# Two transformer layers with four attention branches, then a gated second stage

A Trainium2 kernel in Tile, and a series of changes to it. Each change is traced through the code, then its result is given.

`first` runs two layers: `layer` walks the letters of `ORDER` through latent, window, selected and forgetting attention, and `ffn` follows. `second` then runs pair attention, pooling and gates, and its output tiles `mg` feed the last projection. Weights stream by DMA into `raw` tiles and are split into F32R halves `whi` and `wlo`, and `mm3` adds three of the four half products in PSUM. ScalarE evaluates activations and copies, VectorE and GpSimd do the elementwise work, and TensorE does matmuls and transposes. Tile orders conflicting accesses, with semaphores except between two TensorE instructions, which get queue order only, and hands out the slots of each tag as earlier tiles are released.

## The inputs

The reference program's inputs, by name, type and shape:

~~~text
x: float32 [1, 512, 1024]
norm1: float32 [2, 1024]
w_in: float32 [2, 1024, 2764]
mla_q_norm: float32 [2, 256]
mla_kv_norm: float32 [2, 128]
mla_w_uq: float32 [2, 256, 384]
mla_w_ukv: float32 [2, 128, 512]
swa_sinks: float32 [2, 4]
fox_b_f: float32 [2, 4]
w_out: float32 [2, 1024, 1024]
norm2: float32 [2, 1024]
w_up: float32 [2, 1024, 4096]
w_down: float32 [2, 4096, 1024]
final_norm: float32 [1024]
c_2: float32 [1, 1024]
norm_g_2: float32 [1, 1024]
w_ada_2: float32 [1, 1024, 3072]
b_ada_2: float32 [1, 3072]
w_in_2: float32 [1, 1024, 8192]
pool_w_2: float32 [1, 4, 128, 128]
pool_scale_2: float32 [1, 512]
w_attn_br_2: float32 [1, 512, 1024]
w_pool_br_2: float32 [1, 512, 1024]
w_out_2: float32 [1, 1024, 1024]
rel_bias_2: float32 [32, 24]
final_g_2: float32 [1024]
~~~

## The kernel

This version passes the check below. Parts that the changes do not touch are left out, as marked.

~~~python
import math
from contextlib import ExitStack
import numpy as np
import concourse.bass as bass
import concourse.tile as tile
from concourse import mybir
from concourse._compat import with_exitstack
from concourse.masks import make_identity
F32 = mybir.dt.float32
F32R = mybir.dt.float32r
AF = mybir.ActivationFunctionType
ALU = mybir.AluOpType
PSUM = bass.MemoryType.PSUM
DRAM = bass.MemoryType.DRAM
P = 128
S = 512
NB = S // P
D = 1024
KD = D // P
DFF = 4096
HALF = 512
NEG = -1.0e30
TAKEN = -3.0e38
EPS = 1e-6
TOPK = 128
SEGS, MIXES, PBUFS, PTS, VS = 4, 5, 2, 2, 4
QKS, V2S, PB2, B2S, GATES, PT2 = 6, 3, 2, 7, 4, 3
AHEAD, RAWS, HIS, TMPS, HALVES = 2, 2, 4, 3, 4
FIRST, KZS = 3, 2
ORDER = "LI123AZVPDCBadcb"
BANKS = {"acc": 2, "tq": 1, "tp": 2, "sc": 2, "pv": 1}
HEADS2 = ((0, 0), (0, 1), (1, 0), (1, 1), (2, 0), (2, 1), (1, 2), (2, 2), (0, 2))
FULL = ((0,), (1, 3), (2,))
BAND = ((0, 2), (1, 3))
A_Q, A_KV, A_KR = 0, 256, 384
B_Q, B_K, B_V = 416, 672, 800
C_Q, C_K, C_V = 928, 1184, 1440
C_I, C_W = 1696, 1984
D_Q, D_K, D_V, D_F = 1992, 2248, 2504, 2760
IN_W = 2764
I_N = D_Q - C_I
QKV2, Z2, U2, ZP2, GA2, GP2 = 0, 4608, 5120, 5632, 6144, 7168
def f(ap):
    return ap.bitcast(F32)
def halves(ap):
    return ap[:, :HALF], ap[:, HALF:]
class Kern:
    def __init__(self, ctx, tc, t):
# ... lines 49 to 51 left out
        E = ctx.enter_context
        self.const = E(tc.tile_pool(name="const", bufs=1))
        self.xp = E(tc.tile_pool(name="xp", bufs=1))
        self.hp = E(tc.tile_pool(name="hp", bufs=1))
        self.wp = E(tc.tile_pool(name="wp", bufs=1))
        self.tmp = E(tc.tile_pool(name="tmp", bufs=1))
        self.small = E(tc.tile_pool(name="small", bufs=1))
        self.dram = E(tc.tile_pool(name="dram", bufs=1, space=DRAM))
        self.ps = E(tc.tile_pool(name="ps", bufs=2, space=PSUM))
        c = self.const
        nc.scalar.preload_act_table_set("natural_log_exp_and_others")
        self.ident = c.tile([P, P], F32, tag="ident", name="ident")
        make_identity(nc, self.ident)
        self.x = self.xp.tile([P, NB, D], F32, tag="x", name="x")
        self.plan, self.sent, self.made, self.used = [], 0, 0, 0
        self.raws, self.prepped = {}, {}
        self.whole = set()
        self.turns = 0
        self.lo_engine = nc.vector
    def load_x(self):
        for b in range(NB):
            self.nc.sync.dma_start(self.x[:, b], self.t["x"][0, b * P : (b + 1) * P, :])
            if b == 0:
                g = self.row(self.t["norm1"][0])
                for _ in range(RAWS):
                    self.send()
        return g
    def name(self, s):
        self.n += 1
        return f"{s}_{self.n}"
    def psum(self, tag, cols=HALF):
        return self.ps.tile([P, cols], F32, tag=tag, name=self.name(tag), bufs=BANKS[tag])
    def scratch(self):
        return self.tmp.tile([P, D], F32, tag="tmp", name=self.name("tmp"), bufs=TMPS)
    def half(self):
        return self.tmp.tile([P, S], F32, tag="t2", name=self.name("t2"), bufs=HALVES)
    def stat(self, cols=16):
        return self.small.tile([P, 16], F32, tag="st", name=self.name("st"), bufs=11)[:, :cols]
    def astat(self):
        return self.small.tile([P, NB], F32, tag="sa", name=self.name("sa"), bufs=16)
    def chunk(self, ap):
        return ap.rearrange("(k p) c -> p k c", p=P)
    def send(self):
        ap = self.plan[self.sent]
        kt, cols = ap.shape[1], ap.shape[2]
        raw = self.wp.tile([P, 1024], F32, tag="raw", name=self.name("raw"), bufs=RAWS)
# ... lines 98 to 101 left out
    def make(self):
# ... lines 103 to 113 left out
        hi = self.wp.tile([P, 1024], F32R, tag="whi", name=self.name("whi"), bufs=HIS)[:, :m]
        lo = self.wp.tile([P, 1024], F32R, tag="wlo", name=self.name("wlo"), bufs=HIS)[:, :m]
# ... lines 116 to 120 left out
    def weights(self, count=1):
        while self.made < min(len(self.plan), self.used + count + AHEAD):
            self.make()
        got = [self.prepped.pop(self.used + i) for i in range(count)]
        self.used += count
        return got
    def mm3(self, out, lhsT, rhs, first, last):
        mm = self.nc.tensor.matmul
        mm(out, lhsT[0], rhs[0], start=first, stop=False)
        mm(out, lhsT[0], rhs[1], start=False, stop=False)
        mm(out, lhsT[1], rhs[0], start=False, stop=last)
    def split(self, hi, lo, src, scale=None):
        if scale is None:
            self.nc.scalar.activation(hi, src, AF.Copy)
            self.nc.vector.tensor_tensor(lo, src, f(hi), ALU.subtract)
        else:
            self.nc.scalar.activation(hi, src, AF.Copy, scale=scale)
            self.nc.vector.scalar_tensor_tensor(lo, src, scale, f(hi), ALU.mult, ALU.subtract)
    def token_proj(self, hT, chunks, blk, cols):
        out = self.psum("acc")[:, :cols]
        kts = [(c, k) for c in chunks for k in range(c[0].shape[1])]
        for n, (c, k) in enumerate(kts):
            tok = slice(blk * P, (blk + 1) * P)
            self.mm3(
                out,
                (hT[0][:, n, tok], hT[1][:, n, tok]),
                (c[0][:, k], c[1][:, k]),
                n == 0,
                n == len(kts) - 1,
            )
        return out
    def feature_proj(self, hT, chunk, at, tag="acc"):
        out = self.psum(tag)
        kt = chunk[0].shape[1]
# ... lines 155 to 163 left out
    def rstd(self, ss, width):
        v = self.stat(ss.shape[1])
        self.nc.vector.tensor_scalar(v, ss, 1.0 / width, EPS, ALU.mult, ALU.add)
        return self.rsqrt(v)
    def rsqrt(self, v):
        nc = self.nc
        n = v.shape[1]
        y, a = self.stat(n), self.stat(n)
        nc.scalar.activation(a, v, AF.Ln)
        nc.scalar.activation(y, a, AF.Exp, scale=-0.5)
        if n == 1:
            nc.vector.tensor_scalar(a, y, y, v, ALU.mult, ALU.mult)
            nc.vector.tensor_scalar(a, a, -0.5, 1.5, ALU.mult, ALU.add)
            nc.vector.tensor_scalar(y, y, a, None, ALU.mult)
            return y
        nc.vector.tensor_tensor(a, y, y, ALU.mult)
        nc.vector.tensor_tensor(a, a, v, ALU.mult)
        nc.vector.tensor_scalar(a, a, -0.5, 1.5, ALU.mult, ALU.add)
        nc.vector.tensor_tensor(y, y, a, ALU.mult)
        return y
    def squares(self, dump, src, ms):
        self.nc.scalar.activation(dump, src, AF.Square, scale=D ** -0.5, accum_out=ms)
    def row(self, ap):
        r = self.scratch()
        self.nc.sync.dma_start(r, ap.partition_broadcast(P))
        return r
    def new_hT(self):
        return (
            self.hp.tile([P, KD, S], F32R, tag="hTh", name=self.name("hTh")),
            self.hp.tile([P, KD, S], F32R, tag="hTl", name=self.name("hTl")),
        )
    def norm_to_hT(self, g):
        nc = self.nc
        hT = self.new_hT()
        def block(b):
            h, ms = self.scratch(), self.stat(2)
            for q in range(2):
                cs = slice(q * HALF, (q + 1) * HALF)
                self.squares(h[:, cs], self.x[:, b, cs], ms[:, q : q + 1])
            v = self.stat(1)
            nc.vector.tensor_scalar(v, ms[:, 0:1], ms[:, 1:2], EPS, ALU.add, ALU.add)
            r = self.rsqrt(v)
            for q in range(2):
                cs = slice(q * HALF, (q + 1) * HALF)
                nc.vector.scalar_tensor_tensor(h[:, cs], self.x[:, b, cs], r, g[:, cs], ALU.mult, ALU.mult)
            self.turn(hT, h, b)
        return hT, block
    def turn_bank(self):
        self.turns += 1
        return self.psum(("tp", "tq", "tp")[self.turns % 3])
    def turn(self, hT, h, b):
        for q in range(2):
            pt = self.turn_bank()
            for k in range(4):
                at = (q * 4 + k) * P
                self.nc.tensor.transpose(pt[:, k * P : (k + 1) * P], h[:, at : at + P], self.ident)
            o = [t[:, q * 4 : q * 4 + 4, b * P : (b + 1) * P] for t in hT]
            self.split(o[0], o[1], pt.rearrange("p (k c) -> p k c", k=4))
    def rope(self, dst, src, tab, b):
        nc = self.nc
        H, d = src.shape[1], src.shape[2]
# ... lines 225 to 233 left out
    def seg(self):
        return tuple(
            self.att.tile([P, 4, S], F32R, tag="seg", name=self.name("seg"), bufs=SEGS) for _ in range(2)
        )
    def new_v(self):
        return self.att.tile([P, NB, 2, 2, 64], F32R, tag="v", name=self.name("v"), bufs=self.vbufs)
    def put_v(self, v, b, src):
        self.split(v[:, b, :, 0], v[:, b, :, 1], src)
    def pv(self, out, v, x, j, th, first, last):
        mm = self.nc.tensor.matmul
# ... lines 244 to 249 left out
    def softmax(self, hd):
        nc = self.nc
        spans = hd["spans"] = hd["spans"]() if callable(hd["spans"]) else hd["spans"]
        offs, tot = [], 0
        for k0, n, _ in spans:
            offs.append(tot)
            tot += n
        pb = self.att.tile([P, 1280], F32, tag="p", name=self.name("p"), bufs=PBUFS)
        hd["p"], hd["at"] = pb, offs
        mx, sm, nm, rc = (self.astat() for _ in range(4))
        for i, (k0, n, mask) in enumerate(spans):
            sc = self.psum("sc")[:, :n]
            tok = slice(i * P, (i + 1) * P)
            self.mm3(
                sc, tuple(a[:, tok] for a in hd["q"]), tuple(a[:, k0 : k0 + n] for a in hd["k"]), True, True
            )
            if callable(mask):
                mask = mask(i, n)
            nc.vector.tensor_tensor_reduce(
                out=pb[:, offs[i] : offs[i] + n], in0=sc, in1=mask, scale=1.0, scalar=TAKEN,
                op0=ALU.add, op1=ALU.max, accum_out=mx[:, i : i + 1],
            )
        if hd.get("sink") is not None:
            nc.vector.tensor_scalar(nm, mx, hd["sink"], -1.0, ALU.max, ALU.mult)
        else:
            nc.vector.tensor_scalar(nm, mx, -hd["scale"], None, ALU.mult)
        for i, (k0, n, _) in enumerate(spans):
            s = pb[:, offs[i] : offs[i] + n]
            nc.scalar.activation(
                s, s, AF.Exp, bias=nm[:, i : i + 1], scale=hd["scale"], accum_out=sm[:, i : i + 1]
            )
        if hd.get("sink") is not None:
            es = self.astat()
            nc.scalar.activation(es, nm, AF.Exp, bias=hd["sink"])
            nc.vector.tensor_tensor(sm, sm, es, ALU.add)
        nc.vector.reciprocal(rc, sm)
        for i, (k0, n, _) in enumerate(spans):
            s = pb[:, offs[i] : offs[i] + n]
            nc.scalar.activation(s, s, AF.Copy, scale=rc[:, i : i + 1])
    def new_pt(self):
        return self.att.tile([P, 2, S], F32R, tag="pt", name=self.name("pt"), bufs=self.pts)
# ... lines 291 to 324 left out
    def total(self, pv, rows):
        o = self.att.tile([P, S], F32, tag="total", name=self.name("total"), bufs=1)
        self.nc.scalar.copy(o[0:64], pv[64:128])
        self.nc.vector.tensor_tensor(o[rows], pv[0:64], o[0:64], ALU.add)
        return o[rows]
    def mix(self):
        return self.att.tile([P, 2, S], F32R, tag="mix", name=self.name("mix"), bufs=MIXES)
    def w_out(self, mixes, tags=("acc",)):
        cs = self.weights(2)
        for b in range(NB):
            tok = slice(b * P, (b + 1) * P)
            for half, c in enumerate(cs):
                out = self.psum(tags[b % len(tags)])
                for n, m in enumerate(mixes):
                    self.mm3(
                        out, (m[:, 0, tok], m[:, 1, tok]), (c[0][:, n], c[1][:, n]), n == 0,
                        n == len(mixes) - 1,
                    )
                xs = self.x[:, b, half * HALF : (half + 1) * HALF]
                self.nc.vector.tensor_tensor(xs, out, xs, ALU.add)
# ... lines 345 to 348 left out
        def tok(a, z, kt):
            for k in range(0, KD, kt):
                plan.append(ch(w_in[k * P : min(k + kt, KD) * P, a:z]))
# ... lines 352 to 396 left out
    def consts_first(self):
        nc, c, t = self.nc, self.fc, self.t
        def load(name, shape, src):
            o = c.tile(shape, F32, tag=name, name=name)
            nc.sync.dma_start(o, src)
            return o
# ... lines 403 to 408 left out
        self.ones = c.tile([P, P], F32, tag="ones", name="ones")
        nc.vector.memset(self.ones, 1.0)
    def indexer(self, l, hT):
        nc = self.nc
        chunks = self.weights(3)
        kst = self.att.tile([P, S], F32R, tag="nrow", name=self.name("kst"), bufs=1)
        acc = self.att.tile([P, 256 + 384 + 512], F32, tag="dsa", name=self.name("dsa"), bufs=1)
# ... lines 416 to 421 left out
        def rotate(b):
            pj = self.token_proj(hT, chunks, b, I_N)
            if b:
                r = self.att.tile([P, 320], F32, tag="ir", name=self.name("ir"), bufs=3)[:, :I_N]
# ... lines 426 to 442 left out
    def index_scores(self, b):
# ... lines 444 to 450 left out
        qst = self.att.tile([P, 8, P], F32R, tag="pt", name=self.name("qst"), bufs=self.pts)
# ... lines 452 to 458 left out
        for h in range(8):
            sc = self.psum("sc")[:, :n]
            nc.tensor.matmul(sc, qst[:, h], kst[:, :n], start=True, stop=True)
            e = self.att.tile([P, S], F32, tag="bias", name=self.name("rel"), bufs=2)[:, :n]
# ... lines 463 to 472 left out
    def topk(self, b):
# ... lines 474 to 477 left out
        for _ in range(TOPK // 8):
            m8 = self.small.tile([P, 8], F32, tag="m8", name=self.name("m8"), bufs=2)
# ... lines 480 to 482 left out
        self.tc.cur_priority = at
    def roped(self, hT, ch, sg, at, take=None):
        nc = self.nc
        step = 2 if take else 1
# ... lines 487 to 496 left out
        def turn(b, r):
            pt = self.psum("tq")[:, :256]
            for c in range(2):
                nc.tensor.transpose(pt[:, c * P : (c + 1) * P], r[:, c * P : (c + 1) * P], self.ident)
            o = [t[:, at : at + 2, b * P : (b + 1) * P] for t in sg]
            self.split(o[0], o[1], pt.rearrange("p (m c) -> p m c", m=2))
        self.lagged(rotate, turn)
    def layer(self, l, hT, block):
        mixed = {}
        for what in ORDER:
# ... lines 507 to 510 left out
            elif what in "123":
                self.index_scores(int(what))
                self.topk(int(what))
            elif what == "A":
                self.lat += (self.weights(2),)
                mixed["a"] = [self.latent_pair(0)]
            elif what == "Z":
                mixed["a"].append(self.latent_pair(1))
            elif what == "B":
                mixed["b"] = self.window(l, hT)
            elif what == "C":
                mixed["c"] = self.selected(l, hT)
            elif what == "P":
                self.gated_keys(l, hT)
            elif what == "D":
                mixed["d"] = self.forgetting()
            elif what == "V":
                self.gated_values(l, hT)
            else:
                if what == ORDER[-1]:
                    self.lo_engine = self.nc.vector
                self.w_out(mixed[what], ("acc", "sc") if what == ORDER[-1] else ("acc",))
    def latent_inputs(self, l, hT, block):
        nc, t = self.nc, self.t
        for b in range(NB):
            block(b)
        ch = self.weights(4)
        g = self.half()[:, :384]
        nc.sync.dma_start(g[:, 0:256], t["mla_q_norm"][l].partition_broadcast(P))
        nc.sync.dma_start(g[:, 256:384], t["mla_kv_norm"][l].partition_broadcast(P))
        cT = [self.mix() for _ in range(3)]
        kr = self.att.tile([P, NB, 32], F32, tag="kr", name=self.name("kr"), bufs=1)
        ss = self.stat(2 * NB).rearrange("p (b k) -> p b k", b=NB)
        hs = [self.scratch() for _ in range(2)]
        part = (slice(0, 256), slice(256, 384))
        at = lambda b: hs[b // 2][:, b % 2 * 512 : b % 2 * 512 + 384]
        for b in range(NB):
            pj = self.token_proj(hT, ch, b, 416)
            c = at(b)
            nc.scalar.activation(c, pj[:, 0:384], AF.Copy)
            self.rope(kr[:, b].unsqueeze(1), pj[:, 384:416].unsqueeze(1), self.rope32, b)
            e = self.half()
            for k, cs in enumerate(part):
                nc.scalar.activation(e[:, cs], c[:, cs], AF.Square, accum_out=ss[:, b, k : k + 1])
        nc.vector.tensor_scalar(ss[:, :, 1], ss[:, :, 1], 2.0, None, ALU.mult)
        r = self.rstd(ss.rearrange("p b k -> p (b k)"), 256)
        for b in range(NB):
            c = at(b)
            for k, cs in enumerate(part):
                nc.vector.scalar_tensor_tensor(
                    c[:, cs], c[:, cs], r[:, 2 * b + k : 2 * b + k + 1], g[:, cs], ALU.mult, ALU.mult
                )
            pt = self.turn_bank()[:, :384]
            for k in range(3):
                nc.tensor.transpose(pt[:, k * P : (k + 1) * P], c[:, k * P : (k + 1) * P], self.ident)
            tok = slice(b * P, (b + 1) * P)
            for k in range(3):
                self.split(cT[k][:, 0, tok], cT[k][:, 1, tok], pt[:, k * P : (k + 1) * P])
        self.lat = (cT, kr)
        self.lo_engine = nc.gpsimd
    def latent_pair(self, n):
        nc = self.nc
        cT, kr, (uq, ukv) = self.lat
        sg = self.seg()
        v = self.new_v()
        def heads(b):
            tok = slice(b * P, (b + 1) * P)
            pq = self.psum("acc")
            for k in range(2):
                self.mm3(
                    pq[:, :192], (cT[k][:, 0, tok], cT[k][:, 1, tok]),
                    tuple(w[:, k, n * 192 : (n + 1) * 192] for w in uq), k == 0, k == 1,
                )
            qk = self.half()[:, :384].rearrange("p (h c) -> p h c", c=96)
            src = pq[:, :192].rearrange("p (h c) -> p h c", c=96)
            nc.scalar.copy(qk[:, 0:2, 0:64], src[:, :, 0:64])
            self.rope(qk[:, 0:2, 64:96], src[:, :, 64:96], self.rope32, b)
            pk = self.psum("acc")
            self.mm3(
                pk[:, :256], (cT[2][:, 0, tok], cT[2][:, 1, tok]),
                tuple(w[:, 0, n * 256 : (n + 1) * 256] for w in ukv), True, True,
            )
            src = pk[:, :256].rearrange("p (h c) -> p h c", c=128)
            nc.scalar.copy(qk[:, 2:4, 0:64], src[:, :, 0:64])
            nc.gpsimd.tensor_copy(qk[:, 2:4, 64:96], kr[:, b].unsqueeze(1).to_broadcast([P, 2, 32]))
            self.put_v(v, b, src[:, :, 64:128])
            return qk
        def turn(b, qk):
            pt = self.psum("tq")
            for c in range(4):
                nc.tensor.transpose(pt[0:96, c * P : (c + 1) * P], qk[:, c], self.ident)
            o = [x[0:96, :, b * P : (b + 1) * P] for x in sg]
            self.split(o[0], o[1], pt[0:96].rearrange("p (m c) -> p m c", m=4))
        self.lagged(heads, turn)
        return self.mixed_pair([dict(
            q=tuple(x[0:96, a] for x in sg), k=tuple(x[0:96, 2 + a] for x in sg), spans=self.full_spans,
            scale=96.0 ** -0.5,
        ) for a in range(2)], v, FULL)
    def two_pairs(self, sg, vs, order, **kw):
        out = []
        for n in range(2):
            heads = []
            for a in range(2):
                rows = slice(a * 64, a * 64 + 64)
                hd = dict(q=tuple(x[rows, n] for x in sg), k=tuple(x[rows, 2 + n] for x in sg))
                hd.update({k: x(2 * n + a) if callable(x) else x for k, x in kw.items()})
                heads.append(hd)
            out.append(self.mixed_pair(heads, vs[n], order))
        return out
    def window(self, l, hT):
        nc, t = self.nc, self.t
        sink = self.att.tile([P, 4], F32, tag="sink", name=self.name("sink"), bufs=1)
# ... lines 623 to 625 left out
        def values(b, src):
            for g in range(2):
                self.put_v(vs[g], b, src[:, g * 64 : g * 64 + 64].unsqueeze(1).to_broadcast([P, 2, 64]))
# ... lines 629 to 635 left out
    def gated_values(self, l, hT):
        nc, t = self.nc, self.t
        ch = self.weights(3)
        vs = [self.new_v() for _ in range(2)]
        bf = self.att.tile([P, 4], F32, tag="bf", name=self.name("bf"), bufs=1)
        nc.sync.dma_start(bf, t["fox_b_f"][l].partition_broadcast(P))
        lf = self.att.tile([P, NB, 4], F32, tag="lf", name=self.name("lf"), bufs=1)
        cum = self.att.tile([P, NB, 4], F32, tag="cum", name=self.name("cum"), bufs=1)
        for b in range(NB):
            pj = self.token_proj(hT, ch, b, 260)
            for n in range(2):
                self.put_v(vs[n], b, pj[:, n * P : (n + 1) * P].rearrange("p (h c) -> p h c", c=64))
            nc.vector.tensor_tensor(lf[:, b], pj[:, 256:260], bf, ALU.add)
        y = lf.rearrange("p b h -> p (b h)")
        a = self.stat(16)
        nc.vector.scalar_tensor_tensor(a, y, -1.0, y, ALU.mult, ALU.max)
        nc.scalar.activation(a, a, AF.Exp, scale=-1.0)
        nc.vector.tensor_scalar(a, a, 1.0, None, ALU.add)
        nc.scalar.activation(a, a, AF.Ln)
        nc.vector.scalar_tensor_tensor(y, y, 0.0, a, ALU.min, ALU.subtract)
        pc = self.psum("tq")
        for b in range(NB):
            for k in range(b + 1):
                nc.tensor.matmul(
                    pc[:, b * 4 : b * 4 + 4], self.tri if k == b else self.ones, lf[:, k],
                    start=k == 0, stop=k == b,
                )
        nc.vector.tensor_copy(cum.rearrange("p b h -> p (b h)"), pc[:, :16])
        pt = self.psum("tq")[:16, :P]
        nc.tensor.transpose(pt, cum.rearrange("p b h -> p (b h)"), self.ident)
        rows = self.half()[:16, :P]
        nc.scalar.activation(rows, pt, AF.Copy, scale=-1.0)
        neg = self.dram.tile([16, P], F32, tag="neg", name=self.name("neg"), bufs=1)
        nc.sync.dma_start(neg, rows)
        self.gated = (vs, cum, neg)
    def gated_keys(self, l, hT):
        self.gated_seg = sg = self.seg()
        for n in range(4):
            (c,) = self.weights()
            pj = self.feature_proj(hT, c, 0)
            self.split(sg[0][:, n], sg[1][:, n], pj, 0.125 if n < 2 else None)
    def forgetting(self):
        nc = self.nc
        vs, cum, neg = self.gated
        sg = self.gated_seg
        def spans(hh):
            nrow = self.att.tile([P, S], F32, tag="nrow", name=self.name("nrow"), bufs=1)
            nc.sync.dma_start(
                nrow.rearrange("p (b c) -> p b c", b=NB),
                neg.rearrange("(b h) c -> h b c", h=4)[hh].partition_broadcast(P),
            )
            def bias(i, m):
                o = self.att.tile([P, S], F32, tag="bias", name=self.name("bias"), bufs=2)[:, :m]
                nc.vector.scalar_tensor_tensor(
                    o, nrow[:, :m], cum[:, i, hh : hh + 1], self.causal[:, S - m :], ALU.add, ALU.add
                )
                return o
            return [(0, (i + 1) * P, bias) for i in range(NB)]
        return self.two_pairs(sg, vs, FULL, spans=lambda h: lambda: spans(h), scale=1.0)
    def selected(self, l, hT):
        sg = self.seg()
        self.roped(hT, self.weights(2), sg, 0)
        self.roped(hT, self.weights(2), sg, 2)
        ch = self.weights(2)
        vs = [self.new_v() for _ in range(2)]
        for b in range(NB):
            pj = self.token_proj(hT, ch, b, 256)
            for n in range(2):
                self.put_v(vs[n], b, pj[:, n * P : (n + 1) * P].rearrange("p (h c) -> p h c", c=64))
        return self.two_pairs(sg, vs, FULL, spans=[(0, n, a) for a, n in self.dsa], scale=0.125)
    def first_tiles(self, hT, block, count):
        for b in range(2):
            block(b)
        chunks = self.weights(count)
        outs = [self.psum(("acc", "sc")[n // 2]) for n in range(count)]
        for half in range(2):
            cs = slice(half * 256, (half + 1) * 256)
            for out, c in zip(outs, chunks):
                for k in range(KD):
                    self.mm3(
                        out[:, cs], (c[0][:, k], c[1][:, k]), (hT[0][:, k, cs], hT[1][:, k, cs]),
                        k == 0, k == KD - 1,
                    )
            if half == 0:
                for b in range(2, NB):
                    block(b)
        return outs
    def ffn(self, l):
        nc = self.nc
        hT, block = self.norm_to_hT(self.row(self.t["norm2"][l]))
        for c in range(8):
            if l == 0 and c == 5:
                self.bias_tables()
            acts, ready = [], []
            for n in range(4):
                if c == 0 and n == 0:
                    ready = self.first_tiles(hT, block, 2)
                if ready:
                    pj = ready.pop(0)
                else:
                    (w,) = self.weights()
                    pj = self.feature_proj(hT, w, 0)
                a = self.fp.tile([P, 2, S], F32R, tag="act", name=self.name("act"), bufs=9)
                r = self.scratch()
                nc.scalar.activation(r[:, :S], pj, AF.Relu)
                nc.scalar.activation(a[:, 0], r[:, :S], AF.Square)
                nc.gpsimd.tensor_tensor(r[:, S:], r[:, :S], r[:, :S], ALU.mult)
                nc.vector.tensor_tensor(a[:, 1], r[:, S:], f(a[:, 0]), ALU.subtract)
                acts.append(a)
                if 4 * c + n in range(4, 28):
                    if l == 0:
# ... lines 747 to 749 left out
            def group(b, half, ws):
                out = self.psum(("acc", "sc")[b % 2])
                tok = slice(b * P, (b + 1) * P)
                for n, a in enumerate(acts):
                    w = ws[n // 2]
# ... lines 755 to 757 left out
                xs = self.x[:, b, half * HALF : (half + 1) * HALF]
                nc.vector.tensor_tensor(xs, out, xs, ALU.add)
            if c == 7:
                ws = self.weights(4)
                for b in range(NB):
                    for half in range(2):
                        group(b, half, ws[2 * half : 2 * half + 2])
# ... lines 765 to 769 left out
    def first(self):
        tc, t = self.tc, self.t
        with ExitStack() as es:
            self.fc = es.enter_context(tc.tile_pool(name="fc", bufs=1))
            g = self.load_x()
            self.consts_first()
            hT, block = self.norm_to_hT(g)
            for l in range(2):
                with ExitStack() as e2:
                    self.att = e2.enter_context(tc.tile_pool(name=f"att{l}", bufs=1))
                    self.vbufs, self.pts = VS, PTS
                    self.layer(l, hT, block)
                with ExitStack() as e2:
                    self.fp = e2.enter_context(tc.tile_pool(name=f"ffn{l}", bufs=1))
                    self.ffn(l)
                    if l == 0:
                        g = self.ffn_row(t["norm1"][1])
                        hT, block = self.norm_to_hT(g)
                    else:
                        hT, block = self.between()
                        self.ready = self.first_tiles(hT, block, FIRST)
                        self.lo_engine = self.nc.gpsimd
                        return hT
    def ffn_row(self, ap):
        r = self.fp.tile([P, D], F32, tag="row", name=self.name("row"), bufs=3)
        self.nc.sync.dma_start(r, ap.partition_broadcast(P))
        return r
    def between(self):
        nc, fp = self.nc, self.fp
        rows = [self.ffn_row(r) for r in (self.t["final_norm"], self.mod[1], self.mod[0])]
        self.v1 = self.small.tile([P, 64], F32, tag="v1", name="v1")[:, :NB]
        hT = self.new_hT()
        def block(b):
            x, h = self.x[:, b], fp.tile([P, D], F32, tag="nh", name=self.name("nh"), bufs=3)
            ms, v, v1 = self.stat(4), self.stat(1), self.v1[:, b : b + 1]
            for q in range(2):
                cs = slice(q * HALF, (q + 1) * HALF)
                self.squares(h[:, cs], x[:, cs], ms[:, q : q + 1])
                nc.vector.tensor_tensor(x[:, cs], x[:, cs], rows[0][:, cs], ALU.mult)
                self.squares(h[:, cs], x[:, cs], ms[:, 2 + q : 3 + q])
                (nc.vector if b else nc.gpsimd).tensor_tensor(h[:, cs], x[:, cs], rows[1][:, cs], ALU.mult)
            nc.vector.tensor_scalar(v1, ms[:, 0:1], ms[:, 1:2], EPS, ALU.add, ALU.add)
            nc.vector.scalar_tensor_tensor(v, v1, EPS, ms[:, 2:3], ALU.mult, ALU.add)
            nc.vector.tensor_tensor(v, v, ms[:, 3:4], ALU.add)
            r = self.rsqrt(v)
            for q in range(2):
                cs = slice(q * HALF, (q + 1) * HALF)
                nc.vector.scalar_tensor_tensor(h[:, cs], h[:, cs], r, rows[2][:, cs], ALU.mult, ALU.add)
            self.turn(hT, h, b)
        return hT, block
    def modulation(self, part, k):
        nc, t, ap = self.nc, self.t, self.fp
        (w,) = self.weights()
        if part == 0 and k == 0:
            self.mod = self.dram.tile([3, D], F32, tag="mod", name="mod")
            self.cvec = ap.tile([P, 56], F32, tag="cvec", name="cvec")[:, :KD]
            nc.sync.dma_start(self.cvec, t["c_2"][0].rearrange("(k p) -> p k", p=P))
            self.ones_r = ap.tile([P, 2], F32R, tag="ones_r", name="ones_r")
            nc.vector.memset(f(self.ones_r), 1.0)
        c = self.cvec[:, k : k + 1]
        if k == 0:
            self.ada = ap.tile([P, D], F32, tag="ada", name=f"ada{part}", bufs=1)
# ... lines 832 to 836 left out
        parts = [ap.tile([P, D], F32R, tag="ada_s", name=f"ada_s{part}_{i}", bufs=2) for i in range(2)]
        self.split(parts[0], parts[1], self.ada)
        row = ap.tile([2, D], F32, tag="ada_row", name=f"ada_row{part}", bufs=1)
        b = ap.tile([2, D], F32, tag="ada_b", name=f"ada_b{part}", bufs=1)
# ... lines 841 to 847 left out
        if part == 1:
            g = ap.tile([2, D], F32, tag="ada_b", name="ada_g", bufs=1)
# ... lines 850 to 852 left out
    def bias_tables(self):
        nc, t = self.nc, self.t
        W = 384 + 256 + 256
        self.bt = self.dram.tile([24, P, 384], F32, tag="bt", name="bt")
        with self.tc.tile_pool(name="bias", bufs=1) as bp:
            rb = bp.tile([33, 24], F32, tag="rb", name="rb")
            nc.vector.memset(rb[32:33], 1.0)
            nc.sync.dma_start(rb[0:32], t["rel_bias_2"])
            oh = bp.tile([33, W], F32, tag="oh", name="oh")
            nc.sync.dma_start(oh, t["c_buckets"])
            tb = bp.tile([24, W], F32, tag="tb", name="tb")
# ... lines 864 to 868 left out
            self.btrow = self.dram.tile([24, W], F32, tag="btrow", name="btrow")
# ... lines 870 to 885 left out
    def plan_second(self):
# ... lines 887 to 889 left out
        plan = []
        def pair(hp):
            plan.append(cols(Z2 + hp * P))
            for g, which in HEADS2:
                plan.append(cols(QKV2 + g * 1536 + which * 512 + hp * P))
# ... lines 895 to 900 left out
        pair(1)
        plan.append(ch(t["pool_w_2"][0, 0]))
        pair(2)
        pair(3)
        br = lambda name, n: ch(t[name][0][:, n * P : (n + 1) * P])
        for n in range(8 + GATES):
            if n >= GATES:
                plan.append(br("w_attn_br_2", n - GATES))
            if n < 8:
                plan += [cols(GP2 + n * P), br("w_pool_br_2", n), cols(GA2 + n * P)]
        for half in range(2):
            for k in range(4):
                plan.append(
                    ch(t["w_out_2"][0, k * 256 : (k + 1) * 256, half * HALF : (half + 1) * HALF])
                )
        return plan
    def sigmoid(self, dst, src):
        nc = self.nc
        nc.scalar.activation(dst, src, AF.Exp, scale=-1.0)
        nc.vector.tensor_scalar(dst, dst, 1.0, None, ALU.add)
        nc.vector.reciprocal(dst, dst)
    def b2(self):
        return self.att.tile([P, S], F32, tag="b2", name=self.name("b2"), bufs=B2S)
    def new_qk(self):
        return self.att.tile([P, 2, S], F32R, tag="qk", name=self.name("qk"), bufs=QKS)
    def silu(self, src):
        o, e = self.b2(), self.b2()
        self.nc.scalar.copy(o, src)
        self.sigmoid(e, o)
        self.nc.vector.tensor_tensor(o, o, e, ALU.mult)
        return o
    def head_rows(self, a):
        return slice(a * 64, a * 64 + 64)
    def pair_inputs(self, hp, hT):
        nc = self.nc
        ready = self.ready
        def proj():
            if ready:
                return ready.pop(0)
            (c,) = self.weights()
            return self.feature_proj(hT, c, 0)
        sz = self.silu(proj())
        qk, vs = {}, {}
        for g, which in HEADS2:
# ... lines 945 to 947 left out
            if g and which == 1:
                o = self.att.tile([P, 2, 2, S], F32R, tag="kz", name=self.name("kz"), bufs=KZS)
# ... lines 950 to 970 left out
    def pair_attention(self, hp, sz, qk, vs):
        nc = self.nc
        st = self.att.tile([P, 32], F32, tag="st0", name=self.name("st0"), bufs=2)
        st = st[:, : 4 * NB].rearrange("p (b k) -> p b k", b=NB)
        st1 = self.att.tile([P, 2, 2, 2, NB], F32, tag="st1", name=self.name("st1"), bufs=2)
        bias = [self.bias_tile(2 * hp + a) for a in range(2)]
        pbs = [self.att.tile([P, 1920], F32, tag="p", name=self.name("p"), bufs=PB2) for _ in range(2)]
# ... lines 978 to 980 left out
        d_to = [[st[:, :, 2 * a + 1] for a in range(2)]] + [[st1[:, g, a, 1] for a in range(2)] for g in range(2)]
        def logits(g, a, i, sc):
            at, n = starts[g][i], width(g, i)
            m = bias[a][:, 256 - n : 256] if g == 0 else bias[a][:, 128 + g * P : 256 + g * P]
# ... lines 985 to 1020 left out
        dr = self.dram.tile([S, 4], F32, tag="x0", name=self.name("x0"), bufs=2)
        nc.sync.dma_start(dr.rearrange("(b p) k -> p b k", p=P), st)
        sp = self.att.tile([P, 32], F32, tag="sp", name=self.name("sp"), bufs=2)
        sp = sp[:, : 4 * NB].rearrange("p (c a k) -> p c a k", c=4, a=2)
        nc.sync.dma_start(sp, dr.rearrange("(l c) (a k) -> l c a k", c=4, a=2))
        ms = self.att.tile([P, 3, 2, NB], F32, tag="ms", name=self.name("ms"), bufs=2)
        m0 = sp[:, :, :, 0].rearrange("p c a -> p a c")
        d0 = sp[:, :, :, 1].rearrange("p c a -> p a c")
        M, den, w = (
            self.att.tile([P, 2, NB], F32, tag=k, name=self.name(k), bufs=2) for k in ("M", "den", "wd")
# ... lines 1031 to 1044 left out
        dr = self.dram.tile([S, 2], F32, tag="x1", name=self.name("x1"), bufs=2)
        f0p = self.att.tile([P, NB, 2], F32, tag="f0p", name=self.name("f0p"), bufs=2)
        nc.vector.tensor_copy(f0p, ms[:, 0].rearrange("p a c -> p c a"))
        nc.sync.dma_start(dr.rearrange("(l c) a -> l c a", c=4), f0p)
        f0 = self.att.tile([P, NB, 2], F32, tag="f0", name=self.name("f0"), bufs=2)
        nc.sync.dma_start(f0, dr.rearrange("(b p) a -> p b a", p=P))
        turn = lambda t: t.rearrange("p (l c) -> p l c", c=4)
        for a in range(2):
            pv = self.psum("pv")
            pvc = pv.rearrange("p (c l) -> p c l", c=4)
            for g in (1, 2, 0):
# ... lines 1056 to 1071 left out
                for js in ((0, 2), (1, 3)):
# ... lines 1073 to 1079 left out
                    for x, z in ((0, 2 * P), (2 * P, at)) if at < S else ((0, S),):
                        h = (z - x + 2 * P - 1) // (2 * P)
                        to = [th[:, y, x:z].rearrange("p (h c l) -> p h c l", h=h, c=4) for y in range(2)]
                        self.split(to[0], to[1], pt[:, x:z].rearrange("p (h l c) -> p h c l", h=h, c=4))
                    for y, j in enumerate(js):
                        w = min(2 * P, S - j * P)
# ... lines 1086 to 1088 left out
                        )
            rows = slice(a * 64, a * 64 + 64)
            o = self.total(pv, rows)
            nc.gpsimd.tensor_tensor(
                turn(sz[rows]), o.rearrange("p (c l) -> p l c", c=4), turn(sz[rows]), ALU.mult
            )
        self.split(self.aza[0][:, hp], self.aza[1][:, hp], sz)
    def pool_inputs(self, g, hT):
        nc = self.nc
        u = self.b2()
        (c,) = self.weights()
        nc.scalar.copy(u, self.feature_proj(hT, c, 0))
        s = u
        for i in range(g + 1):
            w = 1 << i
            z = self.b2()
            nc.gpsimd.tensor_copy(z[:, 0:w], s[:, 0:w])
            nc.gpsimd.tensor_tensor(z[:, w:], s[:, w:], s[:, : S - w], ALU.add)
            s = z
        w = 2 << g
        nc.gpsimd.tensor_tensor(s[:, 0:w], s[:, 0:w], self.short[:, g, 0:w], ALU.mult)
        nc.vector.scalar_tensor_tensor(u, s, 1.0 / w, u, ALU.mult, ALU.subtract)
        pl = self.tmp.tile([P, 2, S], F32R, tag="tmp", name=self.name("pl"), bufs=TMPS)
        self.split(pl[:, 0], pl[:, 1], u)
        (c,) = self.weights()
        return pl, self.silu(self.feature_proj(hT, c, 0))
    def pool_mix(self, g, pl, sz):
        (w,) = self.weights()
        o = self.psum("acc")
        self.mm3(o, (w[0][:, 0], w[1][:, 0]), (pl[:, 0], pl[:, 1]), True, True)
        self.nc.vector.scalar_tensor_tensor(sz, o, self.psc[:, g : g + 1], sz, ALU.mult, ALU.mult)
        self.split(self.azp[0][:, g], self.azp[1][:, g], sz)
    def gates(self, n, hT):
        both = (self.b2(), self.b2()) if n % 2 else halves(self.scratch())
        (c,) = self.weights()
        p, a = both
        self.sigmoid(p, self.feature_proj(hT, c, 0))
        (c,) = self.weights()
        self.nc.vector.tensor_tensor(p, self.feature_proj(self.azp, c, 0), p, ALU.mult)
        (c,) = self.weights()
        self.sigmoid(a, self.feature_proj(hT, c, 0))
        return p, a
    def second(self, hT):
        nc, t, tc = self.nc, self.t, self.tc
        xs = self.dram.tile([S, D], F32, tag="xs", name="xs")
        for b in range(NB):
            nc.sync.dma_start(xs[b * P : (b + 1) * P, :], self.x[:, b])
        aza = self.xp.tile([P, 2, 4, S], F32R, tag="x", name="aza")
        self.aza = (aza[:, 0], aza[:, 1])
        with tc.tile_pool(name="att2", bufs=1) as self.att:
            self.vbufs, self.pts = V2S, PT2
            azp = self.att.tile([P, 2, 4, S], F32R, tag="azp", name="azp")
            self.azp = (azp[:, 0], azp[:, 1])
            self.psc = self.att.tile([P, 64], F32, tag="psc", name="psc")[:, :4]
            nc.sync.dma_start(self.psc, t["pool_scale_2"][0].rearrange("(g p) -> p g", p=P))
            self.short = self.att.tile([P, 4, 16], F32, tag="short", name="short")
            nc.sync.dma_start(self.short, t["c_short"].partition_broadcast(P))
            self.pair_attention(0, *self.pair_inputs(0, hT))
            last = None
            for g in (3, 2, 1, 0):
# ... lines 1149 to 1151 left out
                last = now
            for hp in range(1, 4):
                pair = self.pair_inputs(hp, hT)
                if hp == 1:
                    self.pool_mix(0, *last)
                self.pair_attention(hp, *pair)
            mg, ready = [], []
            for n in range(8 + GATES):
                if n >= GATES:
                    (c,) = self.weights()
                    p, a = ready[n - GATES]
                    nc.vector.tensor_tensor(a, self.feature_proj(self.aza, c, 0), a, ALU.mult)
                    nc.gpsimd.tensor_tensor(a, a, p, ALU.add)
                    m = self.new_qk() if len(mg) < QKS else self.new_pt()
                    self.split(m[:, 0], m[:, 1], a)
                    mg.append(m)
                if n < 8:
                    ready.append(self.gates(n, hT))
            xb = self.hp.tile([P, NB, D], F32, tag="hTh", name="xb")
            rows = self.hp.tile([P, 4, D], F32, tag="hTl", name="rows")
            gate, fg = rows[:, 0], rows[:, 1]
            nc.sync.dma_start(gate, self.mod[2].partition_broadcast(P))
            nc.sync.dma_start(fg, t["final_g_2"].partition_broadcast(P))
            for b in range(NB):
                nc.sync.dma_start(xb[:, b], xs[b * P : (b + 1) * P, :])
            r1 = self.rsqrt(self.v1)
            ms = self.att.tile([P, NB, 3], F32, tag="ms2", name="ms2")
            def add(b, cs, w, k):
                n = cs.stop - cs.start
                out = self.psum(("acc", "sc")[b % 2])[:, :n]
                tok = slice(b * P, (b + 1) * P)
                at = cs.start % HALF
                for i in range(8):
# ... lines 1185 to 1192 left out
            def scaled(b, cs):
                nc.gpsimd.tensor_tensor(xb[:, b, cs], xb[:, b, cs], fg[:, cs], ALU.mult)
# ... lines 1195 to 1263 left out
_INS = [
# ... lines 1265 to 1268 left out
def kernel(**inputs):
# ... lines 1270 to 1275 left out
    for name, a in given.items():
        arrays[f"in_{name}_dram"] = a
        args[name] = nc.dram_tensor(
            f"in_{name}_dram", a.shape, mybir.dt.from_np(a.dtype), kind="ExternalInput"
        ).ap()
    args["out"] = nc.dram_tensor("out_0_dram", (1, S, D), F32, kind="ExternalOutput").ap()
# ... lines 1282 to 1286 left out
~~~

## The check

Each version is built for the chip and then run in the instruction-level simulator with its race detector on. The run must end, and the outputs must be finite and agree with the reference within bounds. A version can fail by a data race (a PSUM bank conflict among them), a semaphore race, a deadlock, NaN or inf, wrong values, a read of memory that it has not written, or a refusal by the build. The simulator fills memory that was never written with NaN and refuses most reads of bytes that still belong to an earlier tile. Tile gives a tile its slot at its first write; tiles of one tag take their slots in the order in which the code first writes them, while other ready work may be reordered; a deadlock over slots is found when the kernel is built.

## Change 1, to the kernel above

~~~diff
--- before.py
+++ after.py
@@ -67,7 +67,7 @@
         self.raws, self.prepped = {}, {}
         self.whole = set()
         self.turns = 0
-        self.lo_engine = nc.vector
+        self.lo_engine = nc.gpsimd
     def load_x(self):
         for b in range(NB):
             self.nc.sync.dma_start(self.x[:, b], self.t["x"][0, b * P : (b + 1) * P, :])
~~~

The initial value of `lo_engine` becomes `nc.gpsimd` instead of `nc.vector`, so weight preparation before the first later assignment uses GpSimd. Two things are to be checked: whether every operand handed to `lo_engine` before that assignment lies in SBUF, and whether the slots of `raw`, `whi` and `wlo` are held until the GpSimd instruction and the matmuls have finished with them.

`raw`, `hi` and `lo` are all tiles of `self.wp`, opened as `tc.tile_pool(name="wp", bufs=1)` with no `space=`, so they lie in SBUF. The Trainium skill's PSUM page bars GpSimd from PSUM, where none of the three lies. `make` is also no new ground for that engine: `latent_inputs` ends with `self.lo_engine = nc.gpsimd`, and the branch for `"A"` then calls `self.weights(2)` through the same lines. Every operand is reachable.

In the first call of `latent_inputs`, `self.weights(4)` starts with `used` at 0 and makes 4 + `AHEAD` = 6 chunks against `HIS` = 4 slots. Chunks 0 to 3 are released after `token_proj` for `b` = 3. Those matmuls need chunks 0 to 3 and `hT`; the four `block(b)` calls that fill `hT` stand earlier and take no `wp` tile. Chunks 4 and 5 therefore wait on work that never waits on them.

A tile's release depends on all its accessors, whichever engine they run on, so the `RAWS` = 2 `raw` slots also stay held until the GpSimd read is done. Sharing SBUF ports with VectorE costs time only.

Verdict: it passes the check.

Result: the version passed the check.

## Change 2, on top of change 1

~~~diff
--- before.py
+++ after.py
@@ -171,11 +171,6 @@
         y, a = self.stat(n), self.stat(n)
         nc.scalar.activation(a, v, AF.Ln)
         nc.scalar.activation(y, a, AF.Exp, scale=-0.5)
-        if n == 1:
-            nc.vector.tensor_scalar(a, y, y, v, ALU.mult, ALU.mult)
-            nc.vector.tensor_scalar(a, a, -0.5, 1.5, ALU.mult, ALU.add)
-            nc.vector.tensor_scalar(y, y, a, None, ALU.mult)
-            return y
         nc.vector.tensor_tensor(a, y, y, ALU.mult)
         nc.vector.tensor_tensor(a, a, v, ALU.mult)
         nc.vector.tensor_scalar(a, a, -0.5, 1.5, ALU.mult, ALU.add)
~~~

The one-column branch of `rsqrt` is removed, so a single-column `v` takes the same tensor-by-tensor path as wider ones. Two things are to be checked: whether `v`, `y` and `a` have equal shapes in every one-column call, including slices of `stat` tiles, and whether `a` and `y` hold the values of the same correction step after the in-place updates.

The one-column callers printed are `block` in `norm_to_hT` and `block` in `between`; both pass `v = self.stat(1)`. `rsqrt` reads `n = v.shape[1]`, which is 1, and takes `y, a = self.stat(n), self.stat(n)`. `stat` cuts `[:, :cols]` from a `[P, 16]` tile, so `v`, `y` and `a` are all `[P, 1]` and start at partition 0. Shapes agree, and both inputs of each `tensor_tensor` start in one quadrant, so the hang clause on the Trainium skill's VectorE page does not apply. A call still takes two of the 11 `st` slots.

With y0 = exp(-0.5 ln v), the four lines give a = y0·y0, a = y0²·v, a = 1.5 - 0.5·y0²·v and y = y0·a. None of the four lines writes `v`, and `y` keeps y0 until the fourth line. Each in-place write covers the element it has just read.

Every line reads what the line above wrote, and Tile tracks that read after write and emits the wait. The result is one full correction step, with the product formed as (y·y)·v, and its `[P, 1]` shape still suits the scalar operand `r`.

Verdict: it passes the check.

Result: the version passed the check.

## Change 3, to the kernel above

~~~diff
--- before.py
+++ after.py
@@ -22,6 +22,7 @@
 NEG = -1.0e30
 TAKEN = -3.0e38
 EPS = 1e-6
+LOWEST = -80.0
 TOPK = 128
 SEGS, MIXES, PBUFS, PTS, VS = 4, 5, 2, 2, 4
 QKS, V2S, PB2, B2S, GATES, PT2 = 6, 3, 2, 7, 4, 3
@@ -916,16 +917,21 @@
         return plan
     def sigmoid(self, dst, src):
         nc = self.nc
+        y = self.psum("sc")
         nc.scalar.activation(dst, src, AF.Exp, scale=-1.0)
-        nc.vector.tensor_scalar(dst, dst, 1.0, None, ALU.add)
-        nc.vector.reciprocal(dst, dst)
+        nc.scalar.activation(y, dst, AF.Ln, bias=1.0)
+        nc.scalar.activation(y, y, AF.Exp, scale=-1.0)
+        nc.vector.scalar_tensor_tensor(dst, dst, 1.0, y, ALU.add, ALU.mult)
+        nc.vector.scalar_tensor_tensor(dst, dst, 2.0, y, ALU.subtract, ALU.mult)
+    def bounded(self, dst, src):
+        self.nc.vector.tensor_scalar(dst, src, LOWEST, None, ALU.max)
     def b2(self):
         return self.att.tile([P, S], F32, tag="b2", name=self.name("b2"), bufs=B2S)
     def new_qk(self):
         return self.att.tile([P, 2, S], F32R, tag="qk", name=self.name("qk"), bufs=QKS)
     def silu(self, src):
         o, e = self.b2(), self.b2()
-        self.nc.scalar.copy(o, src)
+        self.bounded(o, src)
         self.sigmoid(e, o)
         self.nc.vector.tensor_tensor(o, o, e, ALU.mult)
         return o
@@ -1092,7 +1098,7 @@
             nc.gpsimd.tensor_tensor(
                 turn(sz[rows]), o.rearrange("p (c l) -> p l c", c=4), turn(sz[rows]), ALU.mult
             )
-        self.split(self.aza[0][:, hp], self.aza[1][:, hp], sz)
+        self.split(self.aza[0][:, hp], self.aza[1][:, hp], sz, -1.0)
     def pool_inputs(self, g, hT):
         nc = self.nc
         u = self.b2()
@@ -1117,7 +1123,7 @@
         o = self.psum("acc")
         self.mm3(o, (w[0][:, 0], w[1][:, 0]), (pl[:, 0], pl[:, 1]), True, True)
         self.nc.vector.scalar_tensor_tensor(sz, o, self.psc[:, g : g + 1], sz, ALU.mult, ALU.mult)
-        self.split(self.azp[0][:, g], self.azp[1][:, g], sz)
+        self.split(self.azp[0][:, g], self.azp[1][:, g], sz, -1.0)
     def gates(self, n, hT):
         both = (self.b2(), self.b2()) if n % 2 else halves(self.scratch())
         (c,) = self.weights()
~~~

`sigmoid` now uses `Ln`, `Exp` and a correction step through a PSUM tile `y`, `silu` bounds its input below, and the splits into `aza` and `azp` scale by -1.0. Two things are to be checked: whether a slot of tag `sc` is available to `y` while `ready` tiles are outstanding, and whether the signs from `sigmoid`, `gates`, `aza` and `azp` give `mg` the reference's sign.

`BANKS` gives `sc` two slots. `first_tiles` with `FIRST` = 3 picks `("acc", "sc")[n // 2]`, so the outstanding tiles take `acc`, `acc` and `sc`. `sz = self.silu(proj())` pops the first, an `acc` tile, and `y` takes the second `sc` slot. The accessors of `y` are the last two activations and the two `scalar_tensor_tensor` lines inside `sigmoid`, none of which needs the third tile. The slot comes back, and each VectorE line has a single PSUM tensor input.

For the signs, put e = exp(-x) and y = 1/(1 + e). The first VectorE line gives (e + 1)·y and the second gives ((e + 1)·y - 2)·y, which is minus the sigmoid. `silu` is negated too, and the new -1.0 on the `aza` and `azp` splits restores both products.

`gates` gets no such factor. There `p` becomes +azp times -sigmoid, `second` makes `a` +aza times -sigmoid, and `a + p` is the negated sum. `self.split(m[:, 0], m[:, 1], a)` has no scale, so every `mg` tile enters the unchanged final projection with the wrong sign. `gates` also skips `bounded`, but that matters only for inputs below `LOWEST`, while the sign is wrong at every element.

Verdict: it gives wrong values.

Result: the version gave wrong values.

~~~text
output 0 (1, 512, 1024): relative error 1.993e+00 (under 2e-2 is asked for); farthest at (0, 400, 855): -11.201701164245605 for 11.062434196472168
~~~

## Change 4, to the kernel above

~~~diff
--- before.py
+++ after.py
@@ -22,6 +22,7 @@
 NEG = -1.0e30
 TAKEN = -3.0e38
 EPS = 1e-6
+LOWEST = -80.0
 TOPK = 128
 SEGS, MIXES, PBUFS, PTS, VS = 4, 5, 2, 2, 4
 QKS, V2S, PB2, B2S, GATES, PT2 = 6, 3, 2, 7, 4, 3
@@ -256,19 +257,24 @@
             tot += n
         pb = self.att.tile([P, 1280], F32, tag="p", name=self.name("p"), bufs=PBUFS)
         hd["p"], hd["at"] = pb, offs
-        mx, sm, nm, rc = (self.astat() for _ in range(4))
+        mx, sm, nm, rc, m1 = (self.astat() for _ in range(5))
+        parts = None
         for i, (k0, n, mask) in enumerate(spans):
             sc = self.psum("sc")[:, :n]
             tok = slice(i * P, (i + 1) * P)
             self.mm3(
                 sc, tuple(a[:, tok] for a in hd["q"]), tuple(a[:, k0 : k0 + n] for a in hd["k"]), True, True
             )
-            if callable(mask):
-                mask = mask(i, n)
-            nc.vector.tensor_tensor_reduce(
-                out=pb[:, offs[i] : offs[i] + n], in0=sc, in1=mask, scale=1.0, scalar=TAKEN,
-                op0=ALU.add, op1=ALU.max, accum_out=mx[:, i : i + 1],
-            )
+            pieces = mask if isinstance(mask, list) else [(0, n, mask)]
+            for (a, z, what), to in zip(pieces, (mx, m1)):
+                nc.vector.tensor_tensor_reduce(
+                    out=pb[:, offs[i] + a : offs[i] + z], in0=sc[:, a:z], in1=what, scale=1.0, scalar=TAKEN,
+                    op0=ALU.add, op1=ALU.max, accum_out=to[:, i : i + 1],
+                )
+            if len(pieces) > 1:
+                parts = slice(1, NB)
+        if parts:
+            nc.vector.tensor_tensor(mx[:, parts], mx[:, parts], m1[:, parts], ALU.max)
         if hd.get("sink") is not None:
             nc.vector.tensor_scalar(nm, mx, hd["sink"], -1.0, ALU.max, ALU.mult)
         else:
@@ -679,18 +685,17 @@
         vs, cum, neg = self.gated
         sg = self.gated_seg
         def spans(hh):
+            src = neg.rearrange("(b h) c -> h b c", h=4)[hh]
             nrow = self.att.tile([P, S], F32, tag="nrow", name=self.name("nrow"), bufs=1)
-            nc.sync.dma_start(
-                nrow.rearrange("p (b c) -> p b c", b=NB),
-                neg.rearrange("(b h) c -> h b c", h=4)[hh].partition_broadcast(P),
-            )
-            def bias(i, m):
-                o = self.att.tile([P, S], F32, tag="bias", name=self.name("bias"), bufs=2)[:, :m]
-                nc.vector.scalar_tensor_tensor(
-                    o, nrow[:, :m], cum[:, i, hh : hh + 1], self.causal[:, S - m :], ALU.add, ALU.add
-                )
-                return o
-            return [(0, (i + 1) * P, bias) for i in range(NB)]
+            nc.sync.dma_start(nrow.rearrange("p (b c) -> p b c", b=NB), src.partition_broadcast(P))
+            own = self.att.tile([P, NB, P], F32, tag="bias", name=self.name("own"), bufs=2)
+            causal = self.causal[:, S - P :].unsqueeze(1).to_broadcast([P, NB, P])
+            nc.vector.tensor_tensor(own, nrow.rearrange("p (b c) -> p b c", b=NB), causal, ALU.add)
+            out = [(0, P, own[:, 0])]
+            for i in range(1, NB):
+                a = i * P
+                out.append((0, a + P, [(a, a + P, own[:, i]), (0, a, nrow[:, :a])]))
+            return out
         return self.two_pairs(sg, vs, FULL, spans=lambda h: lambda: spans(h), scale=1.0)
     def selected(self, l, hT):
         sg = self.seg()
@@ -916,16 +921,21 @@
         return plan
     def sigmoid(self, dst, src):
         nc = self.nc
+        y = self.psum("sc")
         nc.scalar.activation(dst, src, AF.Exp, scale=-1.0)
-        nc.vector.tensor_scalar(dst, dst, 1.0, None, ALU.add)
-        nc.vector.reciprocal(dst, dst)
+        nc.scalar.activation(y, dst, AF.Ln, bias=1.0)
+        nc.scalar.activation(y, y, AF.Exp, scale=-1.0)
+        nc.vector.scalar_tensor_tensor(dst, dst, 1.0, y, ALU.add, ALU.mult)
+        nc.vector.scalar_tensor_tensor(dst, dst, 2.0, y, ALU.subtract, ALU.mult)
+    def bounded(self, dst, src):
+        self.nc.vector.tensor_scalar(dst, src, LOWEST, None, ALU.max)
     def b2(self):
         return self.att.tile([P, S], F32, tag="b2", name=self.name("b2"), bufs=B2S)
     def new_qk(self):
         return self.att.tile([P, 2, S], F32R, tag="qk", name=self.name("qk"), bufs=QKS)
     def silu(self, src):
         o, e = self.b2(), self.b2()
-        self.nc.scalar.copy(o, src)
+        self.bounded(o, src)
         self.sigmoid(e, o)
         self.nc.vector.tensor_tensor(o, o, e, ALU.mult)
         return o
@@ -1092,7 +1102,7 @@
             nc.gpsimd.tensor_tensor(
                 turn(sz[rows]), o.rearrange("p (c l) -> p l c", c=4), turn(sz[rows]), ALU.mult
             )
-        self.split(self.aza[0][:, hp], self.aza[1][:, hp], sz)
+        self.split(self.aza[0][:, hp], self.aza[1][:, hp], sz, -1.0)
     def pool_inputs(self, g, hT):
         nc = self.nc
         u = self.b2()
~~~

The forgetting heads add their bias in two pieces without `cum`, `softmax` joins two maxima, and `sigmoid` is rewritten with `Ln` and `Exp`, with -1.0 on the `aza` split. Two things are to be checked: whether `own`, `nrow`, `mx` and `m1` give each row the reference's softmax, and whether `p` and `a` from `gates` carry the reference's sign once multiplied by the `azp` and `aza` projections.

`cum[:, i, hh : hh + 1]` is one value per query row, so dropping it shifts a whole row and cancels once the row's maximum is subtracted. For `i` = 0 the single piece `own[:, 0]` fills `mx` column 0. For `i` = 1 to 3 the diagonal 128 columns use `own[:, i]` and write `mx`, and the earlier `a` columns use `nrow[:, :a]` and write `m1`. `parts = slice(1, NB)` joins exactly columns 1 to 3, so no unwritten column of `m1` is read. Heads without a list have one piece and leave `parts` at None. The softmax holds.

`sigmoid` ends with ((e + 1)·y - 2)·y, where e = exp(-x) and y = 1/(1 + e): minus the sigmoid. `silu` is therefore negated, and so are both `sz`. The `aza` split carries -1.0 and comes out positive; `self.split(self.azp[0][:, g], self.azp[1][:, g], sz)` carries none, so `azp` stays negative.

In `gates`, `p` is -azp times -sigmoid, which is positive. In `second`, `a` is +aza times -sigmoid, which is negative. `nc.gpsimd.tensor_tensor(a, a, p, ALU.add)` thus forms the pool term minus the attention term where their sum is wanted. `mg` takes that difference unscaled, and the outputs are wrong.

Verdict: it gives wrong values.

Result: the version gave wrong values.

~~~text
output 0 (1, 512, 1024): relative error 6.356e-01 (under 2e-2 is asked for); farthest at (0, 0, 79): -5.106486797332764 for 4.513611316680908
~~~
